# Projecting the attention keys before the queries, with the query/key RMS-norm pipeline reordered across PE, ScalarE and VectorE

A Trainium2 kernel in raw Bass, reviewed for correctness before it was run.

## The reference

~~~python
import math
import jax, jax.numpy as jnp
from jax import lax
import numpy as np
D_MODEL = 2048
BATCH = 1
SEQ = 512
DEPTH = 1
D_SSD = D_MODEL // 2
D_ATT = D_MODEL // 4
D_SC = D_MODEL // 4
D_MIX = D_SSD + D_ATT + D_SC
SSD_HEAD_DIM = 64
SSD_HEADS = D_SSD // SSD_HEAD_DIM
SSD_GROUPS = 2
SSD_HEADS_PER_GROUP = SSD_HEADS // SSD_GROUPS
SSD_STATE = 128
SSD_CONV = 4
SSD_CHUNK = 128
SSD_CONV_DIM = D_SSD + 2 * SSD_GROUPS * SSD_STATE
ATT_HEAD_DIM = 64
ATT_HEADS = D_ATT // ATT_HEAD_DIM
IDX_HEADS = 8
IDX_DIM = 64
TOPK_MAX = 256
Q_BLOCK = 128
REL_BUCKETS = 32
REL_MAX_DIST = 128
SC_GROUPS = 8
SC_CONV = 3
D_FF = 5632
FFN_CONV = 3
NORM_EPS = 1e-6
IN_SIZES = (D_SSD, SSD_CONV_DIM, SSD_HEADS,
            D_ATT, D_ATT, D_ATT,
            IDX_HEADS * IDX_DIM, IDX_DIM, IDX_HEADS,
            D_SC, D_SC, D_SC)
D_IN_PROJ = (D_SSD + SSD_CONV_DIM + SSD_HEADS + 3 * D_ATT
             + IDX_HEADS * IDX_DIM + IDX_DIM + IDX_HEADS + 3 * D_SC)
kernel_name = "hybrid_ssd_dsa_shortconv_block"
def rmsnorm(x, g):
    xf = x.astype(jnp.float32)
    y = xf * lax.rsqrt(jnp.mean(xf * xf, axis=-1, keepdims=True) + NORM_EPS)
    return (y * g.astype(jnp.float32)).astype(x.dtype)
def causal_dwconv(x, w):
    k, c = w.shape
    return lax.conv_general_dilated(
        x, w[:, None, :].astype(x.dtype), window_strides=(1,), padding=[(k - 1, 0)],
        dimension_numbers=('NWC', 'WIO', 'NWC'), feature_group_count=c)
def t5_causal_bucket(dist):
    n = jnp.maximum(dist, 0)
    max_exact = REL_BUCKETS // 2
    large = max_exact + (jnp.log(jnp.maximum(n, max_exact).astype(jnp.float32) / max_exact)
                         / math.log(REL_MAX_DIST / max_exact)
                         * (REL_BUCKETS - max_exact)).astype(jnp.int32)
    large = jnp.minimum(large, REL_BUCKETS - 1)
    return jnp.where(n < max_exact, n, large)
def ssd_chunked_scan(xh, dt, a_head, bm, cm):
    bsz, t = xh.shape[:2]
    nc = t // SSD_CHUNK
    def chunk(a):
        return a.reshape(bsz, nc, SSD_CHUNK, *a.shape[2:])
    x_c = chunk(xh.astype(jnp.float32) * dt[..., None])
    b_c = chunk(bm.astype(jnp.float32))
    c_c = chunk(cm.astype(jnp.float32))
    a_cs = jnp.cumsum(chunk(dt * a_head), axis=2)
    seg = a_cs[:, :, :, None] - a_cs[:, :, None, :]
    tril = jnp.tril(jnp.ones((SSD_CHUNK, SSD_CHUNK), dtype=bool))[:, :, None, None]
    lmat = jnp.exp(jnp.where(tril, seg, -jnp.inf))
    cb = jnp.einsum('bclgn,bcsgn->bclsg', c_c, b_c)
    y_diag = jnp.einsum('bclsg,bclsgr,bcsgrp->bclgrp', cb, lmat, x_c)
    decay_to_end = jnp.exp(a_cs[:, :, -1:] - a_cs)
    chunk_states = jnp.einsum('bclgn,bclgr,bclgrp->bcgrpn', b_c, decay_to_end, x_c)
    chunk_decay = jnp.exp(a_cs[:, :, -1])
    def step(h, inp):
        s_c, d_c = inp
        return h * d_c[..., None, None] + s_c, h
    h0 = jnp.zeros((bsz, SSD_GROUPS, SSD_HEADS_PER_GROUP, SSD_HEAD_DIM, SSD_STATE), jnp.float32)
    _, h_prev = lax.scan(step, h0, (jnp.moveaxis(chunk_states, 1, 0), jnp.moveaxis(chunk_decay, 1, 0)))
    h_prev = jnp.moveaxis(h_prev, 0, 1)
    y_off = jnp.einsum('bclgn,bcgrpn,bclgr->bclgrp', c_c, h_prev, jnp.exp(a_cs))
    return (y_diag + y_off).reshape(bsz, t, SSD_GROUPS, SSD_HEADS_PER_GROUP, SSD_HEAD_DIM)
def ssd_mixer(z, xbc, dt_raw, conv_w, conv_b, dt_bias, a_log, d_skip, norm_g):
    bsz, t, _ = z.shape
    xbc = jax.nn.silu(causal_dwconv(xbc, conv_w) + conv_b.astype(xbc.dtype))
    xs, bm, cm = jnp.split(xbc, [D_SSD, D_SSD + SSD_GROUPS * SSD_STATE], axis=-1)
    xh = xs.reshape(bsz, t, SSD_GROUPS, SSD_HEADS_PER_GROUP, SSD_HEAD_DIM)
    bm = bm.reshape(bsz, t, SSD_GROUPS, SSD_STATE)
    cm = cm.reshape(bsz, t, SSD_GROUPS, SSD_STATE)
    dt = jax.nn.softplus(dt_raw.astype(jnp.float32) + dt_bias.astype(jnp.float32))
    dt = dt.reshape(bsz, t, SSD_GROUPS, SSD_HEADS_PER_GROUP)
    a_head = -jnp.exp(a_log.astype(jnp.float32)).reshape(SSD_GROUPS, SSD_HEADS_PER_GROUP)
    y = ssd_chunked_scan(xh, dt, a_head, bm, cm)
    y = y + xh.astype(jnp.float32) * d_skip.astype(jnp.float32).reshape(SSD_GROUPS, SSD_HEADS_PER_GROUP, 1)
    y = y.reshape(bsz, t, D_SSD) * jax.nn.silu(z.astype(jnp.float32))
    y = rmsnorm(y.reshape(bsz, t, SSD_GROUPS, D_SSD // SSD_GROUPS),
                norm_g.reshape(SSD_GROUPS, D_SSD // SSD_GROUPS))
    return y.reshape(bsz, t, D_SSD).astype(z.dtype)
def dsa_mixer(q, k, v, q_idx, k_idx, w_idx, q_norm, k_norm, rel_bias):
    bsz, t, _ = q.shape
    q = rmsnorm(q.reshape(bsz, t, ATT_HEADS, ATT_HEAD_DIM), q_norm)
    k = rmsnorm(k.reshape(bsz, t, ATT_HEADS, ATT_HEAD_DIM), k_norm)
    v = v.reshape(bsz, t, ATT_HEADS, ATT_HEAD_DIM)
    qi = q_idx.reshape(bsz, t, IDX_HEADS, IDX_DIM)
    top_k = min(TOPK_MAX, t // 4)
    nb = t // Q_BLOCK
    scale = ATT_HEAD_DIM ** -0.5
    key_pos = jnp.arange(t, dtype=jnp.int32)
    gather = jax.vmap(lambda a, i: a[i])
    def to_blocks(a):
        return jnp.moveaxis(a.reshape(bsz, nb, Q_BLOCK, *a.shape[2:]), 1, 0)
    def block(args):
        start, qb, qib, wb = args
        qpos = start + jnp.arange(Q_BLOCK, dtype=jnp.int32)
        rel = jax.nn.relu(jnp.einsum('bqhd,bsd->bqsh', qib, k_idx).astype(jnp.float32))
        score = jnp.einsum('bqsh,bqh->bqs', rel, wb.astype(jnp.float32))
        causal = key_pos[None, :] <= qpos[:, None]
        score = jnp.where(causal[None], score, -jnp.inf)
        _, sel = lax.top_k(score, top_k)
        k_sel = gather(k, sel)
        v_sel = gather(v, sel)
        dist = qpos[None, :, None] - sel
        valid = dist >= 0
        bias = rel_bias[t5_causal_bucket(dist)].astype(jnp.float32)
        logits = (jnp.einsum('bqhd,bqkhd->bhqk', qb, k_sel).astype(jnp.float32) * scale
                  + jnp.moveaxis(bias, -1, 1))
        logits = jnp.where(valid[:, None], logits, -jnp.inf)
        p = jax.nn.softmax(logits, axis=-1).astype(v.dtype)
        return jnp.einsum('bhqk,bqkhd->bqhd', p, v_sel)
    starts = jnp.arange(nb, dtype=jnp.int32) * Q_BLOCK
    out = lax.map(block, (starts, to_blocks(q), to_blocks(qi), to_blocks(w_idx)))
    return jnp.moveaxis(out, 0, 1).reshape(bsz, t, D_ATT)
def setup_inputs(seed: int = 0) -> dict:
    key = jax.random.key(seed)
    ks = jax.random.split(key, 20)
    def nrm(k, shape, s):
        return jax.random.normal(k, shape, jnp.float32) * s
    x = nrm(ks[0], (BATCH, SEQ, D_MODEL), 1.0)
    norm_mix = 1.0 + nrm(ks[1], (DEPTH, D_MODEL), 0.02)
    w_in = nrm(ks[2], (DEPTH, D_MODEL, D_IN_PROJ), D_MODEL ** -0.5)
    ssd_conv_w = nrm(ks[3], (DEPTH, SSD_CONV, SSD_CONV_DIM), SSD_CONV ** -0.5)
    ssd_conv_b = nrm(ks[4], (DEPTH, SSD_CONV_DIM), 0.02)
    dt0 = jnp.exp(jax.random.uniform(ks[5], (DEPTH, SSD_HEADS), jnp.float32,
                                     minval=math.log(1e-3), maxval=math.log(1e-1)))
    ssd_dt_bias = dt0 + jnp.log(-jnp.expm1(-dt0))
    ssd_a_log = jnp.log(jax.random.uniform(ks[6], (DEPTH, SSD_HEADS), jnp.float32, minval=1.0, maxval=16.0))
    ssd_d = 1.0 + nrm(ks[7], (DEPTH, SSD_HEADS), 0.1)
    ssd_norm = 1.0 + nrm(ks[8], (DEPTH, D_SSD), 0.02)
    att_q_norm = 1.0 + nrm(ks[9], (DEPTH, ATT_HEAD_DIM), 0.02)
    att_k_norm = 1.0 + nrm(ks[10], (DEPTH, ATT_HEAD_DIM), 0.02)
    rel_bias = nrm(ks[11], (REL_BUCKETS, ATT_HEADS), 0.5)
    sc_conv_w = nrm(ks[12], (DEPTH, SC_CONV, D_SC), SC_CONV ** -0.5)
    w_out = nrm(ks[13], (DEPTH, D_MIX, D_MODEL), D_MIX ** -0.5)
    norm_ffn = 1.0 + nrm(ks[14], (DEPTH, D_MODEL), 0.02)
    ffn_w_gate = nrm(ks[15], (DEPTH, D_MODEL, D_FF), D_MODEL ** -0.5)
    ffn_w_up = nrm(ks[16], (DEPTH, D_MODEL, D_FF), D_MODEL ** -0.5)
    ffn_conv_w = nrm(ks[17], (DEPTH, FFN_CONV, D_FF), FFN_CONV ** -0.5)
    ffn_w_down = nrm(ks[18], (DEPTH, D_FF, D_MODEL), D_FF ** -0.5)
    return {"x": x, "norm_mix": norm_mix, "w_in": w_in,
            "ssd_conv_w": ssd_conv_w, "ssd_conv_b": ssd_conv_b, "ssd_dt_bias": ssd_dt_bias,
            "ssd_a_log": ssd_a_log, "ssd_d": ssd_d, "ssd_norm": ssd_norm,
            "att_q_norm": att_q_norm, "att_k_norm": att_k_norm, "rel_bias": rel_bias,
            "sc_conv_w": sc_conv_w, "w_out": w_out, "norm_ffn": norm_ffn,
            "ffn_w_gate": ffn_w_gate, "ffn_w_up": ffn_w_up, "ffn_conv_w": ffn_conv_w,
            "ffn_w_down": ffn_w_down}
def reference(x, norm_mix, w_in, ssd_conv_w, ssd_conv_b, ssd_dt_bias, ssd_a_log, ssd_d, ssd_norm,
              att_q_norm, att_k_norm, rel_bias, sc_conv_w, w_out, norm_ffn,
              ffn_w_gate, ffn_w_up, ffn_conv_w, ffn_w_down):
    split_points = np.cumsum(np.array(IN_SIZES))[:-1].tolist()
    for l in range(DEPTH):
        h = rmsnorm(x, norm_mix[l])
        proj = h @ w_in[l]
        (z, xbc, dt_raw, q, k, v, q_idx, k_idx, w_idx,
         sc_b, sc_c, sc_h) = jnp.split(proj, split_points, axis=-1)
        y_ssd = ssd_mixer(z, xbc, dt_raw, ssd_conv_w[l], ssd_conv_b[l], ssd_dt_bias[l],
                          ssd_a_log[l], ssd_d[l], ssd_norm[l])
        y_att = dsa_mixer(q, k, v, q_idx, k_idx, w_idx, att_q_norm[l], att_k_norm[l], rel_bias)
        y_sc = sc_b * causal_dwconv(sc_c * sc_h, sc_conv_w[l])
        x = x + jnp.concatenate([y_ssd, y_att, y_sc], axis=-1) @ w_out[l]
        h2 = rmsnorm(x, norm_ffn[l])
        g = causal_dwconv(h2 @ ffn_w_gate[l], ffn_conv_w[l])
        x = x + (jax.nn.silu(g) * (h2 @ ffn_w_up[l])) @ ffn_w_down[l]
    return x
_drawn_inputs = setup_inputs
def setup_inputs(seed=0):
    import zlib
    import numpy as np
    out = dict(_drawn_inputs(seed))
    spreads = {}
    factors = {'ssd_conv_b': 3.632,
     'ssd_norm': 5.276,
     'att_q_norm': 8.0,
     'att_k_norm': 8.0,
     'norm_ffn': 4.648,
     'rel_bias': 7.434}
    for name, (base, spread) in spreads.items():
        noise = np.random.default_rng([zlib.crc32(name.encode()), seed]).standard_normal(out[name].shape)
        drawn = base * np.exp(spread * noise) if base else spread * noise
        out[name] = __import__('jax').numpy.asarray(drawn.astype(out[name].dtype))
    for name, factor in factors.items():
        out[name] = (out[name] * factor).astype(out[name].dtype)
    return out
~~~

## The kernel before

This version passed the check below.

Parts that the change does not touch are left out, as marked.

~~~python
from contextlib import ExitStack
import numpy as np
import concourse.bass as bass
from concourse import mybir
P = 128
T = 512
D = 2048
KT = D // P
NCH = T // P
D_FF = 5632
FT = D_FF // P
FP = FT // 2
HT = T // 2
FK = KT // 2
KAPPA = [4, 4, 5, 4, 5]
PAIRS = [[0, 1, 2, 20], [3, 4, 5, 21], [6, 7, 8, 9, 10], [11, 12, 13, 14], [15, 16, 17, 18, 19]]
NCHUNK = len(KAPPA)
NPAIR = KT // 2
NUNIT = FT + NPAIR * NCHUNK
KMAX = max(KAPPA)
HEADS = 8
SSD_HEADS = 16
TOPK = 128
BUCKETS = 32
D_SSD, D_ATT, D_SC = 1024, 512, 512
OFF_Z = 0
OFF_XS = OFF_Z + D_SSD
OFF_B = OFF_XS + D_SSD
OFF_C = OFF_B + 256
OFF_DT = OFF_C + 256
OFF_Q = OFF_DT + SSD_HEADS
OFF_K = OFF_Q + D_ATT
OFF_V = OFF_K + D_ATT
OFF_QI = OFF_V + D_ATT
OFF_KI = OFF_QI + 512
OFF_WI = OFF_KI + 64
OFF_SCB = OFF_WI + 8
OFF_SCC = OFF_SCB + D_SC
OFF_SCH = OFF_SCC + D_SC
M_KI, M_DT, M_WI = 0, 64, 96
def proj_tiles():
    tiles = [("misc", 0, None)]
    tiles += [("qi", j, OFF_QI + P * j) for j in range(4)]
    tiles += [("q", j, OFF_Q + P * j) for j in range(4)]
    tiles += [("k", j, OFF_K + P * j) for j in range(4)]
    tiles += [("v", j, OFF_V + P * j) for j in range(4)]
    for s in range(2):
        tiles += [("scb", s, OFF_SCB + P * s), ("scc", s, OFF_SCC + P * s), ("sch", s, OFF_SCH + P * s)]
    tiles += [("conv", j, OFF_B + P * j) for j in range(4)]
    for j in range(8):
        tiles += [("z", j, OFF_Z + P * j), ("conv", 4 + j, OFF_XS + P * j)]
    for s in range(2, 4):
        tiles += [("scb", s, OFF_SCB + P * s), ("scc", s, OFF_SCC + P * s), ("sch", s, OFF_SCH + P * s)]
    return tiles
TILES = proj_tiles()
NPROJ = len(TILES)
TILE_OF = {(kind, j): t for t, (kind, j, _) in enumerate(TILES)}
QN_OUT = 4 * NPROJ
TN_OUT = NPROJ
QN_END = QN_OUT + 4 * KT
NRAW, NW = 4, 8
A11, A12, A21, A22 = 0, 1, 2, 3
ACTS = [0, 1, 2, 6, 3, 5, 4]
B11, T1, T2, T3, T4, B22, B21 = 0, 1, 2, 3, 4, 5, 6
PC_NAMES = [("gmix", 16), ("gffn", 16), ("cw", 48), ("cb", 12), ("scw", 12), ("fcw", 132), ("dskip", 8),
            ("gssd", 8), ("gq", 1), ("gk", 1), ("dtb", 16), ("alog", 16), ("eps", 1)]
PC = {}
_n = 0
for _name, _w in PC_NAMES:
    PC[_name] = _n
    _n += _w
NPC = _n
CM_NAMES = ["ident", "triu", "causal", "ones", "halves"]
NEG = -1.0e30
TAKEN = -3.0e38
EPS = 1e-6
IDX_AT = 4 * 5 + 2
TOPK_AT = IDX_AT + 4
ATT_AT = 4 * 17
SPLIT_AT = 4 * 46
XSUM_Q = 2
X_CUTS = [0, 1, 2, 4, 6, 8, 10, 12, 16]
SQ_AFTER = {7: 0, 9: 1, 11: 2, 13: 3, 15: 4}
SQ_LATE = {0: 5, 1: 6, 2: 7}
WARM = 3
N_IDX = 3 * HEADS
N_ROUND = 3 * (TOPK // 8)
N_ATT = HEADS * NCH
N_PAIR = N_ATT // 2
COPIES = 32
# ... lines 91 to 112 left out
def hybrid_block(nc, xT, w_in, w_out, w_gu, w_dn, params, relb, cmats, onehot, bias_rows, acs_rows, x2_rows, act_hi, act_lo, out):
    F32, F32R = mybir.dt.float32, mybir.dt.float32r
    ALU = mybir.AluOpType
    ACT = mybir.ActivationFunctionType
    with ExitStack() as ctx:
        def sb(name, shape, dt=F32):
            return ctx.enter_context(nc.sbuf_tensor(name, shape, dt))
        def sem(name):
            return ctx.enter_context(nc.semaphore(name))
        KB = 1024
        def at(offset, name, shape, dt=F32):
            with ExitStack() as r:
                if offset:
                    r.enter_context(nc.sbuf_tensor(name + "_below", [P, offset // 4], F32))
                return r.enter_context(nc.sbuf_tensor(name, shape, dt))
        RING, SMALL = 96 * KB, 136 * KB
        WORK = SMALL + 5888
        EXTRA = WORK + 64 * KB
# ... lines 131 to 169 left out
        ctx.enter_context(nc.sbuf_tensor("reserved", [P, (EXTRA + 16 * KB) // 4], F32))
        def C(name):
            return cm[:, CM_NAMES.index(name), :]
        def par(name, j=0, n=1):
            return pc[:, PC[name] + j:PC[name] + j + n]
        def wk(at, n):
# ... lines 176 to 180 left out
        vT = wk(3072, 1024).rearrange("p (j t) -> p j t", j=2)
        nsq = wk(4096, 1024).rearrange("p (j t) -> p j t", j=2)
        pT = wk(4096, 1024).rearrange("p (j t) -> p j t", j=2)
        nrs = wk(5248, 512)
        ntmp = wk(5760, 512)
        qkT = wk(6272, 4096).rearrange("p (j t) -> p j t", j=8)
        zeros = qkT[:, 0, :]
        vtok = wk(10368, 2048).rearrange("p (c d) -> p c d", c=4)
        score_at = {1: 12416, 2: 12416 + 256, 3: 12416 + 640}
# ... lines 190 to 201 left out
        acs = wk(small + 192, 64)
        rq = wk(13568, 32)
        rqt = wk(13600, 32)
        gqk = wk(13632, 1)
        to_end = wk(small + 256, 64)
        total = wk(small + 320, 64)
# ... lines 208 to 233 left out
        ps = ctx.enter_context(nc.psum_tensor("ps", [P, 8, T], F32))
# ... lines 235 to 245 left out
        vec, act_step = sem("vec"), sem("act_step")
        rows_ready, rows_copied, rows_stored, btile_loaded = sem("rows_ready"), sem("rows_copied"), sem("rows_stored"), sem("btile_loaded")
        ki_dup, misc_tok, misc_used = sem("ki_dup"), sem("misc_tok"), sem("misc_used")
        sp_in, sp_exp, dt_ready = sem("sp_in"), sem("sp_exp"), sem("dt_ready")
# ... lines 250 to 253 left out
        mask_ready = sem("mask_ready")
        nq_sq, nq_sum, nq_r0, nq_done = sem("nq_sq"), sem("nq_sum"), sem("nq_r0"), sem("nq_done")
        v_tr, v_tok = sem("v_tr"), sem("v_tok")
        att_s, att_log, att_max, att_exp = sem("att_s"), sem("att_log"), sem("att_max"), sem("att_exp")
# ... lines 258 to 324 left out
        LEFT, RIGHT = 2, 4
        X, Z, Y, MLP = 6, 7, 1, 0
# ... lines 327 to 329 left out
        HI, LO = 0, 1
# ... lines 331 to 512 left out
        def _(pe):
            def quarter(slot, n, dst, src_hi, src_lo, ks, first, last, before=None, between=None):
                pe.wait_ge(lo_ready, n + 1)
                for i, k in enumerate(ks):
                    if before is not None:
                        before(k)
                    w = slice(i * P, (i + 1) * P)
                    s = slot % NW
                    nc.tensor.matmul(dst, whi[:, s, w], src_hi[:, k, :], start=first and i == 0, stop=False)
                    nc.tensor.matmul(dst, wlo[:, s, w], src_hi[:, k, :], start=False, stop=False)
                    if between is not None:
                        between(k)
                    ins = nc.tensor.matmul(dst, whi[:, s, w], src_lo[:, k, :], start=False,
                                           stop=last and i == len(ks) - 1)
                ins.then_inc(w_used, 1)
            def side(t, q):
                a = 4 * t + q
                kind, j, _ = TILES[t - 1] if 0 < t <= NPROJ else ("", 0, 0)
                if (t, q) == (2, 3):
                    nc.tensor.matmul(ps[0:HEADS, 4, 0:384], relt, oneh_t[:, 0:384], start=True, stop=True)
                    nc.tensor.matmul(ps[:, 5, 0:HEADS], oneh_t[:, 384:512], relt, start=True, stop=True).then_inc(rows_ready, 1)
                if (t, q) == (2, XSUM_Q):
                    pe.wait_ge(const_loaded, 16 * 3)
                    pe.wait_ge(x_acc, KT)
                    nc.tensor.matmul(bank(2), C("ones"), sqsum[:, :], start=True, stop=True).then_inc(x_sum, 1)
                if (t, q) == (3, 1):
                    wait_read(pe, 0)
                    for c in range(NCH):
                        ins = nc.tensor.transpose(ps[:, 3, c * P:(c + 1) * P], misc[:, c * P:(c + 1) * P], C("ident"))
                    ins.then_inc(misc_tok, 1)
                if (t, q) == (4, 3):
                    pe.wait_ge(dt_ready, 1)
                    pe.wait_ge(misc_used, 1)
                    nc.tensor.matmul(ps[0:64, 3, 0:P], dta, C("triu"), start=True, stop=True)
                    nc.tensor.matmul(ps[:, 3, P:P + 64], C("triu"), dta, start=True, stop=True)
                    nc.tensor.matmul(ps[:, 3, P + 64:P + 128], C("ones"), dta, start=True, stop=True).then_inc(acs_sum, 1)
                if kind == "q" and q == 2:
                    pe.wait_ge(nq_sq, j + 1)
                    if j == 0:
                        wait_read(pe, 2)
                    for c in range(NCH):
                        ins = nc.tensor.matmul(ps[:, 6, HEADS * c + 2 * j:HEADS * c + 2 * j + 2], nsq[:, j % 2, c * P:(c + 1) * P],
                                               C("halves")[:, 0:P:64], start=True, stop=True)
                    ins.then_inc(nq_sum, 1)
                if kind == "k" and q == 2:
                    pe.wait_ge(nq_sq, 4 + j + 1)
                    if j >= 2:
                        pe.wait_ge(nq_done, j)
                    nc.tensor.matmul(bank(4 + j % 2), C("halves"), nsq[:, j % 2, :], start=True, stop=True).then_inc(nq_sum, 1)
                if kind == "v" and q == 2:
                    wait_read(pe, t - 1)
                    if j >= 2:
                        pe.wait_ge(v_tok, j - 1)
                    for c in range(NCH):
                        ins = nc.tensor.transpose(ps[:, 6 + j % 2, c * P:(c + 1) * P], vT[:, j % 2, c * P:(c + 1) * P], C("ident"))
                    ins.then_inc(v_tr, 1)
                if IDX_AT <= a < IDX_AT + N_IDX // 2:
                    for e in (2 * (a - IDX_AT), 2 * (a - IDX_AT) + 1):
                        b, h = 1 + e // HEADS, e % HEADS
                        if e == 0:
                            wait_read(pe, TILE_OF["qi", 3])
                            wait_read(pe, TILE_OF["qi", 2])
                            pe.wait_ge(ki_dup, 16)
                            pe.wait_ge(acs_copied, 2)
                            pe.wait_ge(acs_diff, 1)
                        if e >= 2:
                            pe.wait_ge(idx_relu, e - 1)
                        rows = slice(64 * (h % 2), 64 * (h % 2) + 64)
                        key = misc if h % 2 == 0 else ki_hi
                        nc.tensor.matmul(ps[:, 2 + e % 2, 0:P * (b + 1)], qi[rows, h // 2, b * P:(b + 1) * P],
                                         key[rows, 0:P * (b + 1)], start=True, stop=True).then_inc(idx_s, 1)
                if ATT_AT <= a < ATT_AT + N_ATT + 3:
                    at, odd = divmod(a - ATT_AT, 2)
                    if odd and 0 <= at - 1 < N_PAIR:
# ... lines 587 to 611 left out
                    if not odd and at < N_PAIR:
                        u = 2 * at
                        h, b = att_unit(u)
                        if u == 0:
                            pe.wait_ge(nq_done, 5)
                        else:
                            pe.wait_ge(att_log, u)
                        for hh in range(2):
                            rows = slice(64 * hh, 64 * hh + 64)
                            nc.tensor.matmul(ps[:, 2 + hh, 0:P * (b + 1)], qkT[rows, h // 2, b * P:(b + 1) * P],
                                             qkT[rows, 4 + h // 2, 0:P * (b + 1)], start=True, stop=True).then_inc(att_s, 1)
                if (t, q) == (27, 3):
                    pe.wait_ge(conv_silu, 4)
# ... lines 625 to 669 left out
            for n in range(8):
                if n >= 4:
                    side(1, n - 4)
                quarter(n, n, acc(n % 2), hhi, hlo, range(4 * (n // 2), 4 * (n // 2) + 4), n < 2, n >= 6,
                        (lambda k: pe.wait_ge(h_hi, k + 1)) if n % 2 == 0 else None,
                        (lambda k: pe.wait_ge(h_lo, k + 1)) if n % 2 == 0 else None)
            for t in range(2, NPROJ):
                for q in range(4):
# ... lines 678 to 681 left out
            for d in range(KT):
# ... lines 683 to 686 left out
                for q in range(4):
                    quarter(4 + q, QN_OUT + 4 * d + q, bank((TN_OUT + d) % 2), yhi, ylo, range(4 * q, 4 * q + 4), q == 0, q == 3,
                            (lambda k: pe.wait_ge(y_lo, k + 1)) if d == 0 else None)
            def product(u, pos, dst, fresh, before=None):
                b, s, n = ACTS[pos], slot(u, pos), width(u) // P
                half = 0 if gate_up(u) else 4 * ((u - FT) // NPAIR % 2)
                for k in range(n):
                    if before is not None:
                        before(k)
                    w = slice(k * P, (k + 1) * P)
# ... lines 697 to 709 left out
            def gate_up_unit(n):
                first = n == 0
                pe.wait_ge(f_lo_pool, lin(n, 5, 1))
                if not first:
                    pe.wait_ge(x_read, lin(n, 1, 0))
                product(n, 0, bank(X), True, (lambda k: pe.wait_ge(h2_lo_even, k + 1)) if first else None)
                pe.wait_ge(f_lo_dve, lin(n, 2, 1))
                if not first:
# ... lines 718 to 778 left out
            with pe.Fori(1, FT // 4 - 1) as i:
                for r in range(4):
                    gate_up_unit((i, r))
            for n in range(FT - 4, FT):
                gate_up_unit(n)
            for n in range(FT, NUNIT):
                down_unit(n)
        @block.scalar
        def _(sc):
            ch_ = Chain(sc, act_step)
            A = nc.scalar.activation
            def high(slot, n, loads, width=T):
                sc.wait_ge(raw_loaded[slot % NRAW], 16 * loads)
                if not isinstance(n, int) or n >= NW:
                    sc.wait_ge(w_used, n - NW + 1)
                A(whi[:, slot % NW, 0:width], raw[:, slot % NRAW, 0:width], ACT.Copy).then_inc(hi_ready, 1)
            def rsqrt(dst, src, scale, done, load=True):
                if load:
                    nc.scalar.preload_act_table_set("natural_log_exp_and_others")
                ch_.link(A(dst, src, ACT.Ln, bias=par("eps"), scale=scale))
                A(dst, dst, ACT.Exp, scale=-0.5).then_inc(done, 1)
            def side(t, q):
                a = 4 * t + q
                kind, j, _ = TILES[t - 1] if 0 < t <= NPROJ else ("", 0, 0)
                if kind in ("q", "k") and q == 0:
                    m = j + (4 if kind == "k" else 0)
                    wait_read(sc, t - 1)
                    if m >= 2:
                        sc.wait_ge(nq_sum, m - 1)
                    A(nsq[:, m % 2, :], qkT[:, m, :], ACT.Square).then_inc(nq_sq, 1)
                if kind == "z" and q == 0:
                    wait_read(sc, t - 1)
                    A(zs[:, j % 2, :], zs[:, j % 2, :], ACT.Silu).then_inc(z_silu, 1)
                if kind == "conv" and q == (2 if j < 4 else 1):
                    sc.wait_ge(conv_done, j + 1)
                    if j > 4:
                        sc.wait_ge(y_done, j - 4)
                    dst = bT[:, j, :] if j < 2 else cT[:, j - 2, :] if j < 4 else xsT
                    ci = 8 + j if j < 4 else j - 4
                    A(dst, cacc, ACT.Silu, bias=par("cb", ci)).then_inc(conv_silu, 1)
                if (t, q) == (2, XSUM_Q):
                    sc.wait_ge(x_sum, 1)
                    rsqrt(sqsum[:, :], bank(2), 1.0 / D, x_r0)
                if (t, q) == (2, 3):
                    sc.wait_ge(rows_ready, 1)
                    A(rrow, ps[0:HEADS, 4, 0:384], ACT.Copy).then_inc(rows_copied, 1)
                    A(far, ps[:, 5, 0:HEADS], ACT.Copy).then_inc(rows_copied, 1)
                if (t, q) == (3, 1):
                    wait_read(sc, 0)
                    sc.dma_start(ki_hi[64:128, :], misc[0:64, :]).then_inc(ki_dup, 16)
                    sc.wait_ge(rows_copied, 2)
                    sc.dma_start(bias_rows.rearrange("r h x -> h r x"),
                                 rrow.unsqueeze(1).to_broadcast([HEADS, COPIES, 384])).then_inc(rows_stored, 16)
                if (t, q) == (3, 3):
                    sc.wait_ge(sp_in, 1)
                    A(sp[1], sp[0], ACT.Exp).then_inc(sp_exp, 1)
                    A(ealog, par("alog", 0, 16), ACT.Exp).then_inc(sp_exp, 1)
                if (t, q) == (5, 0):
                    sc.wait_ge(acs_diff, 1)
                    A(acs_row, ps[0:64, 3, 0:P], ACT.Copy).then_inc(acs_copied, 1)
                    A(total, ps[:, 3, P + 64:P + 128], ACT.Exp).then_inc(acs_copied, 1)
                    sc.wait_ge(acs_copied, 2)
                    sc.dma_start(acs_rows.rearrange("h c l -> (h c) l"), acs_row).then_inc(acs_stored, 16)
                if (t, q) == (5, 0):
                    sc.wait_ge(acs_diff, 1)
                    A(to_end, to_end, ACT.Exp).then_inc(acs_exp, 1)
                if (t, q) == (27, 0) or (t >= 29 and (t - 29) % 2 == 0 and (t - 29) // 2 < 7 and q == 0):
                    j2 = (t - 27) // 2
                    if j2 == 0:
                        sc.wait_ge(acs_stored, 16)
                    else:
                        sc.wait_ge(seg_ready, j2)
                        sc.wait_ge(lt_ready, j2)
                    sc.dma_start(rows.rearrange("p h c l -> p (h c l)"),
                                 acs_rows[2 * j2:2 * j2 + 2].rearrange("(a h) c l -> a (h c l)", a=1).to_broadcast([P, 8 * P])
                                 ).then_inc(rows_loaded, 16)
                if (t, q) == (12, 0):
                    sc.wait_ge(rows_stored, 16)
                    sc.wait_ge(h_lo, KT)
                    for p0 in range(0, P, COPIES):
                        sc.dma_start(btile[p0:p0 + COPIES, :, :],
                                     bass.AP(bias_rows.tensor, P - 1 - p0, [[HEADS * 384 - 1, COPIES], [384, HEADS], [1, 2 * P]])
                                     ).then_inc(btile_loaded, 16)
                if kind == "q" and j == 3 and q == 3:
                    sc.wait_ge(nq_sum, 4)
                    sc.wait_ge(rows_stored, 16)
                    rsqrt(rq, ps[:, 6, 0:32], 1.0 / 64, nq_r0)
                if kind == "k" and q == 3:
                    sc.wait_ge(nq_sum, 4 + j + 1)
                    sc.wait_ge(nq_done, j + 1)
                    rsqrt(nrs, bank(4 + j % 2), 1.0 / 64, nq_r0)
                if IDX_AT <= a < IDX_AT + N_IDX // 2:
                    for e in (2 * (a - IDX_AT), 2 * (a - IDX_AT) + 1):
                        b = 1 + e // HEADS
                        sc.wait_ge(idx_s, e + 1)
                        if e >= 2:
                            sc.wait_ge(idx_acc, e - 1)
                        A(relu[:, e % 2, 0:P * (b + 1)], ps[:, 2 + e % 2, 0:P * (b + 1)], ACT.Relu).then_inc(idx_relu, 1)
                if ATT_AT <= a < ATT_AT + N_ATT + 3:
                    at, odd = divmod(a - ATT_AT, 2)
                    if odd and 0 <= at - 1 < N_PAIR:
                        for u in (2 * (at - 1), 2 * (at - 1) + 1):
                            b = att_unit(u)[1]
                            sc.wait_ge(att_t, u + 1)
                            if u >= 2:
                                sc.wait_ge(att_pv, u - 1)
                            A(pT[:, u % 2, 0:P * (b + 1)], ps[:, 4 + u % 2, 0:P * (b + 1)], ACT.Copy).then_inc(att_pt, 1)
                    u = a - ATT_AT
                    if u < N_ATT:
                        b = att_unit(u)[1]
                        sc.wait_ge(att_max, u + 1)
                        x = logit[:, u % 4, 0:P * (b + 1)]
                        A(x, x, ACT.Exp, bias=nmax[:, u % 4:u % 4 + 1], accum_out=rsum[:, u % 4:u % 4 + 1]).then_inc(att_exp, 1)
                    u = a - ATT_AT - 3
                    if 0 <= u < N_ATT and u % 8 == 7:
                        sc.wait_ge(att_pv, u + 1)
# ... lines 895 to 923 left out
            def square(p):
                if p >= 2:
                    sc.wait_ge(x_acc, 2 * p - 2)
                A(wide(2 + 2 * (p % 2)), resid[:, 2 * p:2 * p + 2, :].rearrange("p a t -> p (a t)"), ACT.Square).then_inc(x_sq, 1)
            for k in range(KT):
                if k % 2 == 0:
                    high(k // 2, k // 2, k // 8 + 1)
                if k in X_CUTS:
                    sc.wait_ge(x_loaded[X_CUTS.index(k)], 16)
                A(hhi[:, k, :], resid[:, k, :], ACT.Copy, scale=par("gmix", k)).then_inc(h_hi, 1)
                if k in SQ_AFTER:
                    square(SQ_AFTER[k])
# ... lines 936 to 956 left out
            def residual(d):
# ... lines 958 to 960 left out
                if d % 2 == 0:
                    if m:
                        sc.wait_ge(h2_t, d)
                        sc.wait_ge(h2_lo_even, m)
                    A(hst[:, 0:2, :].rearrange("p a t -> p (a t)"), x, ACT.Copy, scale=par("gffn", d)).then_inc(h2_ready, 1)
                    A(bank((TN_OUT + d) % 2), x, ACT.Square).then_inc(x2_sq, 1)
                    sc.wait_ge(h2_t, d + 1)
                    A(comb[:, 0:2, HI, m, :], hst[:, 1:3, :], ACT.Copy).then_inc(h2_hi, 1)
                else:
                    if m:
                        sc.wait_ge(h2_lo_odd, m)
                    A(hst[:, 6:8, :].rearrange("p a t -> p (a t)"), x, ACT.Copy, scale=par("gffn", d)).then_inc(h2_ready, 1)
                    A(bank((TN_OUT + d) % 2), x, ACT.Square).then_inc(x2_sq, 1)
                    if d == KT - 1:
                        sc.wait_ge(h2_t, d + 1)
# ... lines 976 to 1005 left out
            def first_tap(j):
                weight = pc[:, bass.ds(lin(j, 3, PC["fcw"] + 2), 1)] if not isinstance(j, int) else par("fcw", 3 * j + 2)
                sc.wait_ge(x_read, lin(j, 1, 1))
                sc.wait_ge(z_read, lin(j, 2, 2))
# ... lines 1010 to 1111 left out
        def _(ve):
            V = nc.vector
# ... lines 1114 to 1119 left out
            def read_out(t):
# ... lines 1121 to 1131 left out
                if kind == "z" and j >= 2:
                    ve.wait_ge(y_done, j - 1)
                dst = {"misc": lambda: misc, "qi": lambda: qi[:, j, :], "q": lambda: qkT[:, m, :], "k": lambda: qkT[:, m, :],
                       "v": lambda: vT[:, j % 2, :], "scb": lambda: scb, "scc": lambda: scm[:, 2:], "sch": lambda: scm[:, 2:],
                       "conv": lambda: cpad[:, 3:], "z": lambda: zs[:, j % 2, :]}[kind]()
# ... lines 1137 to 1143 left out
            def side(t, q):
# ... lines 1145 to 1154 left out
                if (t, q) == (3, 2):
                    ve.wait_ge(misc_tok, 1)
                    m3 = bank(3).rearrange("p (c n) -> p c n", c=4)
                    V.tensor_copy(widx, m3[:, :, M_WI:M_WI + HEADS])
                    V.tensor_tensor(sp[2], m3[:, :, M_DT:M_DT + SSD_HEADS],
                                    par("dtb", 0, 16).unsqueeze(1).to_broadcast([P, 4, SSD_HEADS]), ALU.add).then_inc(misc_used, 1)
                    ve.wait_ge(misc_used, 1)
                    V.scalar_tensor_tensor(sp[0], sp[2], -1.0, sp[2], ALU.mult, ALU.min).then_inc(sp_in, 1)
                if (t, q) == (4, 0):
                    ve.wait_ge(sp_exp, 2)
                    u, x, den, z2, p = sp[1], sp[2], sp[3], sp[4], sp[5]
                    ch_.link(V.tensor_scalar(den, u, 2.0, None, ALU.add))
                    ch_.link(V.reciprocal(den, den))
                    ch_.link(V.tensor_tensor(u, u, den, ALU.mult))
                    ch_.link(V.tensor_tensor(z2, u, u, ALU.mult))
                    ch_.link(V.tensor_scalar(p, z2, LOG1P[8], None, ALU.mult))
                    for i in range(7, 0, -1):
                        ch_.link(V.scalar_tensor_tensor(p, p, LOG1P[i], z2, ALU.add, ALU.mult))
                    ch_.link(V.scalar_tensor_tensor(p, p, 1.0, u, ALU.add, ALU.mult))
                    ch_.link(V.tensor_scalar(x, x, 0.0, None, ALU.max))
                    ch_.link(V.scalar_tensor_tensor(dt, p, 2.0, x, ALU.mult, ALU.add))
                    V.scalar_tensor_tensor(dta.rearrange("p (h c) -> p c h", h=SSD_HEADS), dt, -1.0, ealog.unsqueeze(1).to_broadcast([P, 4, SSD_HEADS]),
                                           ALU.mult, ALU.mult).then_inc(dt_ready, 1)
                if (t, q) == (5, 0):
                    ve.wait_ge(acs_sum, 1)
                    ch_.link(V.tensor_copy(acs, ps[:, 3, P:P + 64]))
                    V.tensor_tensor(to_end, ps[:, 3, P + 64:P + 128], acs, ALU.subtract).then_inc(acs_diff, 1)
                kind2, j2 = TILES[t - 2][:2] if 2 <= t <= NPROJ + 1 else ("", 0)
                if kind2 == "q" and j2 == 3 and q == 1:
                    ve.wait_ge(nq_r0, 1)
                    newton(rq, rqt, ps[:, 6, 0:32], 64)
                    ch_.link(V.tensor_scalar(rq, rq, 0.125, None, ALU.mult))
                    V.tensor_tensor(gqk, par("gq"), par("gk"), ALU.mult).then_inc(nq_done, 1)
                if kind2 == "k" and q == 1:
                    m = 4 + j2
                    ve.wait_ge(nq_r0, j2 + 2)
                    newton(nrs, ntmp, bank(4 + m % 2), 64)
                    wait_read(ve, t - 2)
                    if j2 == 0:
                        ve.wait_ge(nq_done, 1)
                    V.scalar_tensor_tensor(qkT[:, m, :], qkT[:, m, :], gqk, nrs, ALU.mult, ALU.mult).then_inc(nq_done, 1)
                if kind == "v" and q == 3:
                    ve.wait_ge(v_tr, j + 1)
                    V.tensor_copy(vtok[:, :, j * P:(j + 1) * P], bank(6 + j % 2).rearrange("p (c d) -> p c d", c=4)).then_inc(v_tok, 1)
                if IDX_AT <= a < IDX_AT + N_IDX // 2:
                    for e in (2 * (a - IDX_AT), 2 * (a - IDX_AT) + 1):
                        b, h = 1 + e // HEADS, e % HEADS
                        ve.wait_ge(idx_relu, e + 1)
                        r = relu[:, e % 2, 0:P * (b + 1)]
                        if h == 0:
                            V.tensor_scalar(score[b], r, widx[:, b, h:h + 1], None, ALU.mult).then_inc(idx_acc, 1)
                        else:
                            ve.wait_ge(idx_acc, e)
                            V.scalar_tensor_tensor(score[b], r, widx[:, b, h:h + 1], score[b], ALU.mult, ALU.add).then_inc(idx_acc, 1)
                        if h == HEADS - 1:
                            ve.wait_ge(idx_acc, e + 1)
                            ch_.link(V.tensor_tensor(score[b][:, b * P:], score[b][:, b * P:], C("causal"), ALU.add))
                if a in rounds_of:
                    for r in rounds_of[a]:
                        b, last = 1 + r // (TOPK // 8), r % (TOPK // 8) == TOPK // 8 - 1
                        ch_.link(V.max(top8, score[b]))
                        ch_.link(V.match_replace(score[b], top8, score[b], TAKEN))
                        if last:
                            V.tensor_scalar(score[b], score[b], 0.5 * TAKEN, NEG, ALU.is_gt, ALU.mult).then_inc(mask_ready, 1)
                if attending:
                    u = a - ATT_AT
                    if u < N_ATT:
# ... lines 1222 to 1229 left out
                        x, near = logit[:, u % 4, 0:P * (b + 1)], P * max(b - 1, 0)
                        scale = rq[:, HEADS * b + h:HEADS * b + h + 1]
                        if near:
                            V.tensor_scalar(x[:, 0:near], ps[:, 2 + u % 2, 0:near], scale, far[:, h:h + 1], ALU.mult, ALU.add)
# ... lines 1234 to 1236 left out
                        ch_.link(V.tensor_tensor_reduce(out=x, in0=x, in1=C("causal") if b == 0 else score[b], scale=1.0,
                                                        scalar=TAKEN, op0=ALU.add, op1=ALU.max, accum_out=rmax[:, s]))
                        V.tensor_scalar(nmax[:, s], rmax[:, s], -1.0, None, ALU.mult).then_inc(att_max, 1)
                    u = a - ATT_AT - 1
                    if 0 <= u < N_ATT:
# ... lines 1242 to 1244 left out
                        x = logit[:, u % 4, 0:P * (b + 1)]
                        V.tensor_scalar(x, x, rinv[:, s], None, ALU.mult).then_inc(att_p, 1)
                if q == 0 and attending:
                    read_out(t - 1)
                if kind == "sch" and q == (1 if j < 2 else 0):
                    ch_.link(V.tensor_scalar(scu, scm[:, 2:], par("scw", 3 * j + 2), None, ALU.mult))
                    ch_.link(V.scalar_tensor_tensor(scu, scm[:, 1:T + 1], par("scw", 3 * j + 1), scu, ALU.mult, ALU.add))
                    ch_.link(V.scalar_tensor_tensor(scu, scm[:, 0:T], par("scw", 3 * j), scu, ALU.mult, ALU.add))
                    V.tensor_tensor(resid[:, 12 + j, :], scu, scb, ALU.mult).then_inc(sc_done, 1)
                if kind == "conv" and q == 0:
# ... lines 1255 to 1257 left out
                    ci = 8 + j if j < 4 else j - 4
                    ch_.link(V.tensor_scalar(cacc, cpad[:, 3:], par("cw", 4 * ci + 3), None, ALU.mult))
                    ch_.link(V.scalar_tensor_tensor(cacc, cpad[:, 2:2 + T], par("cw", 4 * ci + 2), cacc, ALU.mult, ALU.add))
                if kind == "conv" and q == (1 if j < 4 else 0):
                    ci = 8 + j if j < 4 else j - 4
                    ch_.link(V.scalar_tensor_tensor(cacc, cpad[:, 1:1 + T], par("cw", 4 * ci + 1), cacc, ALU.mult, ALU.add))
                    V.scalar_tensor_tensor(cacc, cpad[:, 0:T], par("cw", 4 * ci), cacc, ALU.mult, ALU.add).then_inc(conv_done, 1)
                if (t, q) == (28, 0):
                    ve.wait_ge(bc_prep, 1)
# ... lines 1267 to 1271 left out
                if t >= 28:
# ... lines 1273 to 1315 left out
                    if (t - 30) % 2 == 0 and 0 <= (t - 30) // 2 < 8 and q == 2:
                        j2 = (t - 30) // 2
                        y = resid[:, j2, :]
                        ve.wait_ge(y_ready, j2 + 1)
                        ch_.link(V.scalar_tensor_tensor(y, xsT, par("dskip", j2), bank(7), ALU.mult, ALU.add))
                        ve.wait_ge(z_silu, j2 + 1)
                        ch_.link(V.tensor_tensor(y, y, zs[:, j2 % 2, :], ALU.mult))
# ... lines 1323 to 1331 left out
                    for j3 in {(37, 2): (0,), (38, 3): (1,), (39, 2): (2,), (40, 1): (3,), (45, 2): (4, 5, 6, 7)}.get((t, q), ()):
                        V.scalar_tensor_tensor(resid[:, j3, :], resid[:, j3, :], par("gssd", j3), nrs,
                                               ALU.mult, ALU.mult).then_inc(gn_done, 1)
                if SPLIT_AT <= a < SPLIT_AT + 16:
# ... lines 1336 to 1351 left out
            for k in range(KT):
                ve.wait_ge(h_hi, k + 1)
                V.scalar_tensor_tensor(hlo[:, k, :], resid[:, k, :], par("gmix", k), hhi[:, k, :].bitcast(F32),
                                       ALU.mult, ALU.subtract).then_inc(h_lo, 1)
                if k - 2 in SQ_AFTER:
# ... lines 1357 to 1449 left out
            def tap(j, i):
                weight = pc[:, bass.ds(lin(j, 3, PC["fcw"] + 2 - i), 1)] if not isinstance(j, int) else par("fcw", 3 * j + 2 - i)
                if i == 1:
                    ve.wait_ge(tap0_done, lin(j, 1, 1))
# ... lines 1454 to 1623 left out
def constants():
    i = np.arange(P)
    r, c = i[:, None], i[None, :]
    m = {"ident": r == c, "triu": r <= c, "causal": np.where(c > r, NEG, 0.0),
         "ones": np.ones((P, P)), "halves": (r // 64) == (c // 64)}
# ... lines 1629 to 1633 left out
def lay_out(x, norm_mix, w_in, ssd_conv_w, ssd_conv_b, ssd_dt_bias, ssd_a_log, ssd_d, ssd_norm, att_q_norm, att_k_norm,
# ... lines 1635 to 1640 left out
    for kind, j, at in TILES:
# ... lines 1642 to 1647 left out
        else:
            cols.append(w[:, at:at + P])
    def tiles(blocks):
        return np.ascontiguousarray(np.stack([b.reshape(-1, P, P).transpose(1, 0, 2).reshape(P, -1) for b in blocks]))
    a["w_in"] = tiles(cols)
    a["w_out"] = tiles([w_out[0][:, d * P:(d + 1) * P] for d in range(KT)])
    def quads(left, right, pairs):
        even = [slice(2 * m * P, (2 * m + 1) * P) for m in pairs]
# ... lines 1656 to 1681 left out
    put("gq", np.tile(att_q_norm[0], 2)[:, None])
    put("gk", np.tile(att_k_norm[0], 2)[:, None])
    put("dtb", np.tile(ssd_dt_bias[0][None, :], (P, 1)))
    put("alog", np.tile(ssd_a_log[0][None, :], (P, 1)))
# ... lines 1686 to 1690 left out
def kernel(**inputs):
# ... lines 1692 to 1696 left out
    args = [nc.dram_tensor(n, v.shape, f32, kind="ExternalInput").ap() for n, v in arrays.items()]
    bias_rows = nc.dram_tensor("bias_rows", (COPIES, HEADS, 384), f32, kind="Internal").ap()
    acs_rows = nc.dram_tensor("acs_rows", (SSD_HEADS, NCH, P), f32, kind="Internal").ap()
    x2_rows = nc.dram_tensor("x2_rows", (KT, P, T), f32, kind="Internal").ap()
    act_hi = nc.dram_tensor("act_hi", (7, P, FP, HT), f32, kind="Internal").ap()
    act_lo = nc.dram_tensor("act_lo", (7, P, FP, HT), f32, kind="Internal").ap()
    out = nc.dram_tensor("outT", (KT, P, T), f32, kind="ExternalOutput").ap()
# ... lines 1704 to 1707 left out
~~~

## The change

The projection loop now produces the four key tiles at places 5 to 8 and the four query tiles at places 9 to 12. The wide per-key normalisation therefore runs early, and only the small per-query factor `rq` remains before the value tiles. The counts on `nq_sq`, `nq_sum`, `nq_r0` and `nq_done` are renumbered so that keys take 1 to 4 and queries follow. The product `gqk` moves to the first key, guarded by `rows_stored`. Attention still starts on `nq_done` 5.

~~~diff
--- before.py
+++ after.py
@@ -40,10 +40,10 @@
 M_KI, M_DT, M_WI = 0, 64, 96
 def proj_tiles():
     tiles = [("misc", 0, None)]
     tiles += [("qi", j, OFF_QI + P * j) for j in range(4)]
+    tiles += [("k", j, OFF_K + P * j) for j in range(4)]
     tiles += [("q", j, OFF_Q + P * j) for j in range(4)]
-    tiles += [("k", j, OFF_K + P * j) for j in range(4)]
     tiles += [("v", j, OFF_V + P * j) for j in range(4)]
     for s in range(2):
         tiles += [("scb", s, OFF_SCB + P * s), ("scc", s, OFF_SCC + P * s), ("sch", s, OFF_SCH + P * s)]
     tiles += [("conv", j, OFF_B + P * j) for j in range(4)]
@@ -546,19 +546,19 @@
                     nc.tensor.matmul(ps[0:64, 3, 0:P], dta, C("triu"), start=True, stop=True)
                     nc.tensor.matmul(ps[:, 3, P:P + 64], C("triu"), dta, start=True, stop=True)
                     nc.tensor.matmul(ps[:, 3, P + 64:P + 128], C("ones"), dta, start=True, stop=True).then_inc(acs_sum, 1)
                 if kind == "q" and q == 2:
-                    pe.wait_ge(nq_sq, j + 1)
+                    pe.wait_ge(nq_sq, 4 + j + 1)
                     if j == 0:
                         wait_read(pe, 2)
                     for c in range(NCH):
                         ins = nc.tensor.matmul(ps[:, 6, HEADS * c + 2 * j:HEADS * c + 2 * j + 2], nsq[:, j % 2, c * P:(c + 1) * P],
                                                C("halves")[:, 0:P:64], start=True, stop=True)
                     ins.then_inc(nq_sum, 1)
                 if kind == "k" and q == 2:
-                    pe.wait_ge(nq_sq, 4 + j + 1)
+                    pe.wait_ge(nq_sq, j + 1)
                     if j >= 2:
-                        pe.wait_ge(nq_done, j)
+                        pe.wait_ge(nq_done, j - 1)
                     nc.tensor.matmul(bank(4 + j % 2), C("halves"), nsq[:, j % 2, :], start=True, stop=True).then_inc(nq_sum, 1)
                 if kind == "v" and q == 2:
                     wait_read(pe, t - 1)
                     if j >= 2:
@@ -801,12 +801,13 @@
                 a = 4 * t + q
                 kind, j, _ = TILES[t - 1] if 0 < t <= NPROJ else ("", 0, 0)
                 if kind in ("q", "k") and q == 0:
                     m = j + (4 if kind == "k" else 0)
+                    place = j + (4 if kind == "q" else 0)
                     wait_read(sc, t - 1)
-                    if m >= 2:
-                        sc.wait_ge(nq_sum, m - 1)
-                    A(nsq[:, m % 2, :], qkT[:, m, :], ACT.Square).then_inc(nq_sq, 1)
+                    if place >= 2:
+                        sc.wait_ge(nq_sum, place - 1)
+                    A(nsq[:, j % 2, :], qkT[:, m, :], ACT.Square).then_inc(nq_sq, 1)
                 if kind == "z" and q == 0:
                     wait_read(sc, t - 1)
                     A(zs[:, j % 2, :], zs[:, j % 2, :], ACT.Silu).then_inc(z_silu, 1)
                 if kind == "conv" and q == (2 if j < 4 else 1):
@@ -859,14 +860,15 @@
                         sc.dma_start(btile[p0:p0 + COPIES, :, :],
                                      bass.AP(bias_rows.tensor, P - 1 - p0, [[HEADS * 384 - 1, COPIES], [384, HEADS], [1, 2 * P]])
                                      ).then_inc(btile_loaded, 16)
                 if kind == "q" and j == 3 and q == 3:
-                    sc.wait_ge(nq_sum, 4)
+                    sc.wait_ge(nq_sum, 8)
                     sc.wait_ge(rows_stored, 16)
                     rsqrt(rq, ps[:, 6, 0:32], 1.0 / 64, nq_r0)
                 if kind == "k" and q == 3:
-                    sc.wait_ge(nq_sum, 4 + j + 1)
-                    sc.wait_ge(nq_done, j + 1)
+                    sc.wait_ge(nq_sum, j + 1)
+                    if j:
+                        sc.wait_ge(nq_done, j)
                     rsqrt(nrs, bank(4 + j % 2), 1.0 / 64, nq_r0)
                 if IDX_AT <= a < IDX_AT + N_IDX // 2:
                     for e in (2 * (a - IDX_AT), 2 * (a - IDX_AT) + 1):
                         b = 1 + e // HEADS
@@ -1180,19 +1182,19 @@
                     ch_.link(V.tensor_copy(acs, ps[:, 3, P:P + 64]))
                     V.tensor_tensor(to_end, ps[:, 3, P + 64:P + 128], acs, ALU.subtract).then_inc(acs_diff, 1)
                 kind2, j2 = TILES[t - 2][:2] if 2 <= t <= NPROJ + 1 else ("", 0)
                 if kind2 == "q" and j2 == 3 and q == 1:
-                    ve.wait_ge(nq_r0, 1)
+                    ve.wait_ge(nq_r0, 5)
                     newton(rq, rqt, ps[:, 6, 0:32], 64)
-                    ch_.link(V.tensor_scalar(rq, rq, 0.125, None, ALU.mult))
-                    V.tensor_tensor(gqk, par("gq"), par("gk"), ALU.mult).then_inc(nq_done, 1)
+                    V.tensor_scalar(rq, rq, 0.125, None, ALU.mult).then_inc(nq_done, 1)
                 if kind2 == "k" and q == 1:
                     m = 4 + j2
-                    ve.wait_ge(nq_r0, j2 + 2)
+                    if j2 == 0:
+                        ve.wait_ge(rows_stored, 16)
+                        ch_.link(V.tensor_tensor(gqk, par("gq"), par("gk"), ALU.mult))
+                    ve.wait_ge(nq_r0, j2 + 1)
                     newton(nrs, ntmp, bank(4 + m % 2), 64)
                     wait_read(ve, t - 2)
-                    if j2 == 0:
-                        ve.wait_ge(nq_done, 1)
                     V.scalar_tensor_tensor(qkT[:, m, :], qkT[:, m, :], gqk, nrs, ALU.mult, ALU.mult).then_inc(nq_done, 1)
                 if kind == "v" and q == 3:
                     ve.wait_ge(v_tr, j + 1)
                     V.tensor_copy(vtok[:, :, j * P:(j + 1) * P], bank(6 + j % 2).rearrange("p (c d) -> p c d", c=4)).then_inc(v_tok, 1)
~~~

## The check

The check is the build for the chip, then a run in the instruction-level simulator with its race detector on. The run must end, and the outputs must be finite and agree with the reference within bounds. The ways it can end:

A. it passes
B. a data race: two accesses to the same memory (SBUF, PSUM or DRAM) that nothing orders, a PSUM bank conflict among them
C. a semaphore race: a wait that different increments can meet, or an increment or clear that is not ordered with a wait and can change what the wait sees
D. deadlock or hang: instructions wait on each other for ever, whether the build finds the cycle, the simulator stops, or the run times out
E. NaN or inf turns up in an output or on the way
F. wrong values: finite, but they differ from the reference by more than the check allows
G. a read of memory that was never written or still holds another tile's data, or an access out of bounds
H. the build refuses the kernel: no space, an operand or instruction that the hardware rules do not allow, or a check of the builder such as low-precision accumulation
I. the chip stops the program with an error

## The review, before the run

**Places.** `side(t, q)` handles tile `t - 1`. Keys now fall at t = 6..9, queries at t = 10..13, and values at t = 14..17 as before. VectorE finishes key j2 at (7 + j2, 1) and the query factor at (14, 1). Weights are laid out by iterating `TILES`, so the columns follow the new order.

**Counts.**
- `nq_sq` and `nq_sum`: the square at `place` p waits for `nq_sum` ≥ p − 1, which frees the `nsq` slot last used by place p − 2. PE waits for j + 1 on keys and 4 + j + 1 on queries. Safe.
- `nq_r0`: keys give 1..4 and the query factor gives 5. VectorE waits for j2 + 1 and 5. Safe.
- `nq_done`: keys give 1..4 and `rq` gives 5. ScalarE reuses `nrs` for key j after `nq_done` ≥ j. PE reuses bank 4 + j % 2 for j ≥ 2 after j − 1, which is the completion of key j − 2. Safe.
- No cycle: ScalarE (6 + j, 3) needs PE (6 + j, 2) and VectorE (6 + j, 1). The latter needs ScalarE (5 + j, 3).

**Buffers.**
- Banks 4 and 5 earlier held the relative-bias rows. ScalarE copies them at (2, 3) and waits for `rows_copied` 2 at (3, 1). The first key sum waits on a later ScalarE square. Safe.
- `rq` and `gqk` seem to share space with `rrow`. Both writers are behind `rows_stored` 16.
- The last write of `rq` is no longer chained. VectorE next reads it in attention, where `att_s` comes from PE after `nq_done` 5. Ordered transitively.
- `nrs` and `ntmp` are now live from t = 6, overlapping the index scoring (a = 22..33). The allocation of `relu` is not shown. An alias there would be a second hazard.
- Numerics are unchanged: the same factors are applied to keys and logits.

**Bank 6 deserves the least trust.** The query sums go to `ps[:, 6, 0:32]`, the last at (13, 2). ScalarE reads them in `rsqrt(rq, ps[:, 6, 0:32], ...)` at (13, 3). VectorE reads them again in `newton(rq, rqt, ps[:, 6, 0:32], 64)` at (14, 1).

The first value tile is transposed at (14, 2) into `ps[:, 6 + j % 2, ...]`. With j = 0 that is all 512 columns of bank 6.

PE's only explicit wait there is `wait_read(pe, t - 1)`, that is, tile 13. VectorE reads tile 13 out at (14, 0), before the Newton step. That wait can be met while the step has not begun. `v_tok` is awaited only for j ≥ 2, and `nq_done` 5 only at a = 68, t = 17.

In the earlier order VectorE finished `rq` at (10, 1) as `nq_done` 1. PE waited for `nq_done` 3 at the last key, (13, 2), before any value transpose. That incidental edge covered bank 6. The new key waits all come before the query sums and cannot replace it.

The remaining possible path is the weight stream: `quarter` waits for `lo_ready`. The producer of the low parts is not shown. It is most likely GpSimd, fed by ScalarE's `hi_ready`, and neither waits for the query Newton step. Only a low split on VectorE placed after this step would order the two.

PE normally arrives about two quarters (24 matmuls) later, so values would probably come out right. Time is not an ordering. The Trainium skill's PSUM page requires PE writes and VectorE or ScalarE reads of one bank and quadrant to be kept apart by a semaphore. A race detector should report PE's transpose against VectorE's read. A `pe.wait_ge(nq_done, 5)` before the j = 0 value transposes would close it.

Chances: A 0.11, B 0.79, C 0.02, D 0.02, E 0.01, F 0.03, G 0.01, H 0.01, I 0.00.

Forecast: B.

## The result

The version failed with a data race.

~~~text
PsumBankConflict: PSUM bank conflict (core 0): PE WRITE(ps) and the earlier Activation READ(ps) both use PSUM bank 6, partitions 0-31, and nothing orders them: the earlier instruction is Activation instruction #146 and engine PE is only synchronized with Activation instructions through #143. Two engines may not access one 2048-byte PSUM bank within the same 32-partition quadrant at the same time, reads included and whether or not their bytes overlap (here partitions 0-127 on Activation and 0-127 on PE): the bank is one single-ported RAM per partition and the hardware does not arbitrate. On trn2 the NEFF runs to completion and NRT reports TRAINIUM_NC_ERROR_TYPE_PSUM_COLLISION (NRT_EXEC_COMPLETED_WITH_ERR, code 1004), a colliding read can return corrupted data and a colliding Activation or DVE write is mostly dropped; measured for every pairing of a PE write, an Activation read or write and a DVE read or write in one block, clean across quadrants and across banks. Order the two with a semaphore wait, or put them on different banks. (neuron-cc's scheduler fences such pairs, in a pass concourse does not run; Tile serializes the accesses to each PSUM bank.)
Prior Instruction I-11513 : ACT Activation out=[dt.float32@work_set+13568:[[16384, 128], [1, 32]]] in=[dt.float32@ps_set+3072:[[4096, 128], [1, 32]], dt.float32@pc_set+286:[[287, 128], [1, 1]], 0.015625, 0] func=ActivationFunctionType.Ln  update:S[act_step]++1
Current Instruction I-3264 :  PE Matmult wait:S[acc_read1]>=7 out=[dt.float32@ps_set+3072:[[4096, 128], [1, 128]]] in=[dt.float32@cm_set:[[640, 128], [1, 128]], dt.float32@work_set+3072:[[16384, 128], [1, 128]]] start_tensor_calc=True stop_tensor_calc=True is_transpose=True tile_size=(128, 128) tile_position=(0, 0) 
~~~

## The repair

A later version passed the same check. Against the failing version:

~~~diff
--- before.py
+++ after.py
@@ -543,21 +543,21 @@
                 if (t, q) == (4, 3):
                     pe.wait_ge(dt_ready, 1)
                     pe.wait_ge(misc_used, 1)
                     nc.tensor.matmul(ps[0:64, 3, 0:P], dta, C("triu"), start=True, stop=True)
                     nc.tensor.matmul(ps[:, 3, P:P + 64], C("triu"), dta, start=True, stop=True)
                     nc.tensor.matmul(ps[:, 3, P + 64:P + 128], C("ones"), dta, start=True, stop=True).then_inc(acs_sum, 1)
                 if kind == "q" and q == 2:
                     pe.wait_ge(nq_sq, 4 + j + 1)
                     if j == 0:
-                        wait_read(pe, 2)
+                        pe.wait_ge(nq_done, 3)
                     for c in range(NCH):
-                        ins = nc.tensor.matmul(ps[:, 6, HEADS * c + 2 * j:HEADS * c + 2 * j + 2], nsq[:, j % 2, c * P:(c + 1) * P],
+                        ins = nc.tensor.matmul(ps[:, 4, HEADS * c + 2 * j:HEADS * c + 2 * j + 2], nsq[:, j % 2, c * P:(c + 1) * P],
                                                C("halves")[:, 0:P:64], start=True, stop=True)
                     ins.then_inc(nq_sum, 1)
                 if kind == "k" and q == 2:
                     pe.wait_ge(nq_sq, j + 1)
                     if j >= 2:
                         pe.wait_ge(nq_done, j - 1)
                     nc.tensor.matmul(bank(4 + j % 2), C("halves"), nsq[:, j % 2, :], start=True, stop=True).then_inc(nq_sum, 1)
                 if kind == "v" and q == 2:
                     wait_read(pe, t - 1)
@@ -857,19 +857,19 @@
                     sc.wait_ge(rows_stored, 16)
                     sc.wait_ge(h_lo, KT)
                     for p0 in range(0, P, COPIES):
                         sc.dma_start(btile[p0:p0 + COPIES, :, :],
                                      bass.AP(bias_rows.tensor, P - 1 - p0, [[HEADS * 384 - 1, COPIES], [384, HEADS], [1, 2 * P]])
                                      ).then_inc(btile_loaded, 16)
                 if kind == "q" and j == 3 and q == 3:
                     sc.wait_ge(nq_sum, 8)
                     sc.wait_ge(rows_stored, 16)
-                    rsqrt(rq, ps[:, 6, 0:32], 1.0 / 64, nq_r0)
+                    rsqrt(rq, ps[:, 4, 0:32], 1.0 / 64, nq_r0)
                 if kind == "k" and q == 3:
                     sc.wait_ge(nq_sum, j + 1)
                     if j:
                         sc.wait_ge(nq_done, j)
                     rsqrt(nrs, bank(4 + j % 2), 1.0 / 64, nq_r0)
                 if IDX_AT <= a < IDX_AT + N_IDX // 2:
                     for e in (2 * (a - IDX_AT), 2 * (a - IDX_AT) + 1):
                         b = 1 + e // HEADS
                         sc.wait_ge(idx_s, e + 1)
@@ -1178,19 +1178,19 @@
                     V.scalar_tensor_tensor(dta.rearrange("p (h c) -> p c h", h=SSD_HEADS), dt, -1.0, ealog.unsqueeze(1).to_broadcast([P, 4, SSD_HEADS]),
                                            ALU.mult, ALU.mult).then_inc(dt_ready, 1)
                 if (t, q) == (5, 0):
                     ve.wait_ge(acs_sum, 1)
                     ch_.link(V.tensor_copy(acs, ps[:, 3, P:P + 64]))
                     V.tensor_tensor(to_end, ps[:, 3, P + 64:P + 128], acs, ALU.subtract).then_inc(acs_diff, 1)
                 kind2, j2 = TILES[t - 2][:2] if 2 <= t <= NPROJ + 1 else ("", 0)
                 if kind2 == "q" and j2 == 3 and q == 1:
                     ve.wait_ge(nq_r0, 5)
-                    newton(rq, rqt, ps[:, 6, 0:32], 64)
+                    newton(rq, rqt, ps[:, 4, 0:32], 64)
                     V.tensor_scalar(rq, rq, 0.125, None, ALU.mult).then_inc(nq_done, 1)
                 if kind2 == "k" and q == 1:
                     m = 4 + j2
                     if j2 == 0:
                         ve.wait_ge(rows_stored, 16)
                         ch_.link(V.tensor_tensor(gqk, par("gq"), par("gk"), ALU.mult))
                     ve.wait_ge(nq_r0, j2 + 1)
                     newton(nrs, ntmp, bank(4 + m % 2), 64)
                     wait_read(ve, t - 2)
~~~

## Which parts matter

Each of these was run through the same check:

- only the part of the repair at lines 552 to 554 (from `wait_read(pe, 2)`) of the failing version: produced NaN or inf ("NonfiniteError: dt.float32@ps_set+3072:[[4096, 128], [1, 32]]_acted has 2092 nan elements, 51.07421875%")
- only the part of the repair at lines 866 to 866 (from `rsqrt(rq, ps[:, 6, 0:32], 1.0 / 64, nq_r0)`) of the failing version: failed with a data race ("PsumBankConflict: PSUM bank conflict (core 0): DVE READ(ps) and the earlier PE WRITE(ps) both use PSUM bank 6, partitions 0-31, and nothing orders them: the earlier instruction is PE instruction #757 and engine DVE is only synchronized with PE instructions through #729. Two engines may not access one 2048-byte PSUM bank within the same 32-partition quadrant at the same time, reads included and whether or not their bytes overlap (here partitions 0-127 on PE and 0-127 on DVE): the bank is one single-ported RAM per partition and the hardware does not arbitr")
- only the part of the repair at lines 1187 to 1187 (from `newton(rq, rqt, ps[:, 6, 0:32], 64)`) of the failing version: failed with a data race, as before
- the repair without its part at lines 552 to 554 (from `wait_read(pe, 2)`) of the failing version: passed the check
- the repair without its part at lines 866 to 866 (from `rsqrt(rq, ps[:, 6, 0:32], 1.0 / 64, nq_r0)`) of the failing version: produced NaN or inf ("NonfiniteError: dt.float32@ps_set+3072:[[4096, 128], [1, 32]]_acted has 2092 nan elements, 51.07421875%")
- the repair without its part at lines 1187 to 1187 (from `newton(rq, rqt, ps[:, 6, 0:32], 64)`) of the failing version: failed with a data race ("PsumBankConflict: PSUM bank conflict (core 0): DVE READ(ps) and the earlier PE WRITE(ps) both use PSUM bank 6, partitions 0-31, and nothing orders them: the earlier instruction is PE instruction #757 and engine DVE is only synchronized with PE instructions through #729. Two engines may not access one 2048-byte PSUM bank within the same 32-partition quadrant at the same time, reads included and whether or not their bytes overlap (here partitions 0-127 on PE and 0-127 on DVE): the bank is one single-ported RAM per partition and the hardware does not arbitr")

## Why

**The fault.** Bank 6 has two uses that matter here. The query sums go to `ps[:, 6, HEADS * c + 2 * j:HEADS * c + 2 * j + 2]`. The value transposes go to `ps[:, 6 + j % 2, c * P:(c + 1) * P]`. Moving the keys ahead of the queries put the two uses next to each other, with no semaphore between the last readers of the first and the first writer of the second.

**Both ends of the message.**
- The Activation is an `Ln` with scale 0.015625 (1/64), output at `work_set+13568` (`rq`) and input at `ps_set+3072`. Since 3072 = 6 · 512, that is bank 6. It is the first activation of `rsqrt(rq, ps[:, 6, 0:32], 1.0 / 64, nq_r0)` at (13, 3).
- The PE instruction is a transpose from `work_set+3072` (`vT`, slot 0) into `ps_set+3072`. The first value tile is `TILES[13]`, so its `side` runs at t = 14 and calls `wait_read(pe, 13)`. Tile 13 is the seventh odd tile, which matches `S[acc_read1]>=7`. So this is j = 0.

That wait covers the copy of tile 13 to `vT` and what is ordered before it, not the `Ln` at (13, 3) or the Newton step at (14, 1). The `v_tok` wait applies to j ≥ 2 only, and in the shown code PE awaits `nq_done` 5 only when attention starts.

**Why the old order was safe.** `rq` was finished as `nq_done` 1. PE's key waits, `pe.wait_ge(nq_done, j)` for j = 2 and 3, came after it and before any value tile. In the new order the key waits come before the query sums.

**The second pair.** `newton(rq, rqt, ps[:, 6, 0:32], 64)` reads bank 6 at (14, 1). The run with only line 866 changed reports a DVE read of bank 6 against an earlier PE write. VectorE's copies of the value transposes wait for `v_tr`, so in the shown code that read is the Newton step. Query sums are already ordered with VectorE through `nq_sum` 8 and `nq_r0` 5, so the shown code leaves the value transposes as the writer.

The numbers fit. From #729 to #757 is 28, which is two quarters of 12 matmuls plus four transposes, if #729 ends tile 13's accumulation. That read-out wait is not printed.

**What the repair does.** It moves the query statistics to bank 4.
- **Lines 866 and 1187** take the ScalarE and VectorE reads off bank 6. Both are needed. Line 1187 alone gives the race as before. Line 866 alone, or the repair without 1187, gives the DVE race.
- **Lines 552 to 554** write the sums to bank 4, after `pe.wait_ge(nq_done, 3)`. That count is the end of key 2, the last earlier user of bank 4. The next users of bank 4 are the attention transposes, behind `nq_done` 5.

**What the runs of 552 to 554 mean.** The repair passes without this part, so the check does not need it. By the code it is still needed. Without it, `rq` is computed from columns 0 to 31 of bank 4, which hold key 2's sums of squares, while the query sums in bank 6 go unread. That silences the race and leaves the wrong query factor, which the value bounds did not catch. Key and query sums are likely of similar size, but that is not measured.

When this part is kept without line 866, ScalarE reads bank 6 with no sums in it, and 2092 of the 4096 `Ln` results are NaN. About half, not all, suggests signed leftover data and not unwritten memory. Which data is not shown.

So the full repair cures the fault. A smaller alternative is `pe.wait_ge(nq_done, 5)` before the j = 0 value transposes, with bank 6 kept. It is acyclic in the shown code: not run.

**Not settled.** The evidence does not say which edge gave PE its knowledge through Activation #143.

## On a chip

Yes: the Trainium skill's PSUM page says the hardware does not arbitrate two engines on one bank and quadrant, raises `PSUM_COLLISION`, and mostly returns wrong data to a colliding read. Without an exact overlap, a transpose that lands before the Newton step replaces the query sums with value data, which follows from the code. No chip run is shown, so how often either would happen is open.

## The review in hindsight

The forecast B was right, and so were the bank and the missing edge. The deciding step was comparing PE's waits in the two orders: "The new key waits all come before the query sums and cannot replace it."

The review listed both readers but expected the report to name VectorE's read. The tool stopped first at ScalarE's `Ln`, and the line 866 run then showed the VectorE pair, so both were exposed.

One statement does not hold up: "PE normally arrives about two quarters (24 matmuls) later, so values would probably come out right." It assumed VectorE would be on schedule, though its own stream (read-out, then Newton) was never timed. In the line 866 run the PE write to bank 6 is the earlier access and the DVE read the later one.

The covering edge in the old order also came sooner than stated. `nq_done` 2, awaited at key j = 2, already implied that `rq` was finished.

## What to carry to other kernels

When pipeline stages are reordered, list for each PSUM bank its last accesses on every engine, reads included, and the next access by another engine, and find the wait or chain of waits that joins them. A wait written for another buffer may have been the only edge, and renumbering its counts need not keep it.

When a statistic moves to another bank, move the writer and every reader together. A partial move here passed the check while, by the code, it read the wrong sums, so a pass does not prove that the readers follow the writer.
